# A change to a kernel

A Trainium2 kernel in Tile for eight cores. Each change is traced through the code before it is run; then its result is given, and at the end why.

## The inputs

From the reference program:

~~~python
D_MODEL = 1024
BATCH = 1
SEQ = 512
DEPTH = 2
GRID_W = 64
NA_HEADS = 8
NA_HEAD_DIM = 64
NA_WIN_ROWS = 8
NA_WIN_COLS = 16
NA_WIDTH = NA_HEADS * NA_HEAD_DIM
MLA_HEADS = 8
MLA_Q_RANK = 384
MLA_KV_RANK = 256
MLA_NOPE_DIM = 64
MLA_ROPE_DIM = 32
MLA_V_DIM = 64
MLA_WIDTH = MLA_HEADS * MLA_V_DIM
ROPE_BASE = 10000.0
Q_BLOCK = 128
N_EXPERTS = 16
EC_CAPACITY = 2
EXPERT_FF = 1024
PLE_DIM = 256
RMS_EPS = 1e-6
IN_SPLITS = [NA_WIDTH, NA_WIDTH, NA_WIDTH, MLA_Q_RANK, MLA_KV_RANK, MLA_ROPE_DIM, D_MODEL, D_MODEL]
IN_COLS = sum(IN_SPLITS)
IN_CUTS = [int(c) for c in np.cumsum(IN_SPLITS)[:-1]]
kernel_name = "hybrid_na_mla_ec_moe_encoder"
_drawn_inputs = setup_float32
def setup_float32(seed: int = 0) -> dict:
    key = jax.random.key(0)
    ks = jax.random.split(key, 24)
    def nrm(k, shape, scale):
        return jax.random.normal(k, shape, jnp.float32) * scale
    def gain(k, shape):
        return 1.0 + 0.01 * jax.random.normal(k, shape, jnp.float32)
    L, D = DEPTH, D_MODEL
    return {
        "x": nrm(ks[0], (BATCH, SEQ, D), 1.0),
        "p": nrm(ks[1], (DEPTH, BATCH, SEQ, PLE_DIM), 1.0),
        "norm_mix": gain(ks[2], (L, D)),
        "w_in": nrm(ks[3], (L, D, IN_COLS), D ** -0.5),
        "na_rpb": nrm(ks[4], (L, NA_HEADS, 2 * NA_WIN_ROWS - 1, 2 * NA_WIN_COLS - 1), 0.02),
        "mla_q_norm": gain(ks[5], (L, MLA_Q_RANK)),
        "mla_wq_up": nrm(ks[6], (L, MLA_Q_RANK, MLA_HEADS * (MLA_NOPE_DIM + MLA_ROPE_DIM)), MLA_Q_RANK ** -0.5),
        "mla_kv_norm": gain(ks[7], (L, MLA_KV_RANK)),
        "mla_wkv_up": nrm(ks[8], (L, MLA_KV_RANK, MLA_HEADS * (MLA_NOPE_DIM + MLA_V_DIM)), MLA_KV_RANK ** -0.5),
        "w_na_o": nrm(ks[9], (L, NA_WIDTH, D), NA_WIDTH ** -0.5),
        "w_mla_o": nrm(ks[10], (L, MLA_WIDTH, D), MLA_WIDTH ** -0.5),
        "w_out": nrm(ks[11], (L, D, D), D ** -0.5),
        "norm_moe": gain(ks[12], (L, D)),
        "w_router": nrm(ks[13], (L, D, N_EXPERTS), D ** -0.5),
        "moe_w1": nrm(ks[14], (L, N_EXPERTS, D, EXPERT_FF), D ** -0.5),
        "moe_w3": nrm(ks[15], (L, N_EXPERTS, D, EXPERT_FF), D ** -0.5),
        "moe_w2": nrm(ks[16], (L, N_EXPERTS, EXPERT_FF, D), EXPERT_FF ** -0.5),
        "norm_ple": gain(ks[17], (L, D)),
        "ple_gate_w": nrm(ks[18], (L, D, D), D ** -0.5),
        "ple_w": nrm(ks[19], (L, PLE_DIM, D), PLE_DIM ** -0.5),
        "norm_final": gain(ks[20], (D,)),
    }
def setup_float32(seed=0):
    import zlib
    import numpy as np
    out = dict(_drawn_inputs(seed))
    spreads = {}
    factors = {'norm_mix': 8.0,
     'na_rpb': 8.0,
     'mla_q_norm': 8.0,
     'mla_kv_norm': 8.0,
     'norm_moe': 4.176,
     'norm_ple': 185.445,
     'norm_final': 200.0}
    for name, (base, spread) in spreads.items():
        noise = np.random.default_rng([zlib.crc32(name.encode()), seed]).standard_normal(out[name].shape)
        drawn = base * np.exp(spread * noise) if base else spread * noise
        out[name] = __import__('jax').numpy.asarray(drawn.astype(out[name].dtype))
    for name, factor in factors.items():
        out[name] = (out[name] * factor).astype(out[name].dtype)
    return out
def setup_inputs():
    return {k: jnp.asarray(v).astype(jnp.bfloat16) for k, v in setup_float32(0).items()}
~~~

## The kernel

This version passes the check below. Parts that the changes do not touch are left out, as marked.

~~~python
import numpy as np
import ml_dtypes
import concourse.bass as bass
from concourse import mybir
BF = mybir.dt.bfloat16
F16 = mybir.dt.float16
F32 = mybir.dt.float32
A = mybir.AluOpType
AF = mybir.ActivationFunctionType
AX = mybir.AxisListType
CORES = ("core_a", "core_b", "hbm")
# ... lines 12 to 19 stand in the diff
        "x": (None, CORES, None),
        "p": (None, None, CORES, None),
        "na_rpb": (None, CORES, None, None),
# ... lines 23 to 28 left out
BLK_START = [0, 8, 24, 32]
KIND_OF_BLK = [0, 1, 1, 2]
KIND_DELTA = [0, -8, -16]
def _tables():
    t = {}
    t["ident"] = np.eye(128, dtype=np.float32)
    misc = np.zeros((128, 128), np.float32)
# ... lines 36 to 46 stand in the diff
        for qc in range(16):
            col = 16 * j + qc
# ... lines 49 to 77 left out
def kernel(tc, ins, outs):
    nc = tc.nc
    tabs = _tables()
    dram = {k: nc.inline_tensor(v, name="tab_" + k) for k, v in tabs.items()}
    pid = nc.sync.partition_id()
    rpb_pad = nc.dram_tensor("rpb_pad", [2, 15, 64], BF, kind="Internal")
    out = outs[0]
    with tc.sbuf_pool(name="const", bufs=1) as cp, tc.sbuf_pool(name="wts", bufs=1) as wp, \
            tc.sbuf_pool(name="work", bufs=1) as sp, tc.psum_pool(name="ps", bufs=8) as pp, \
            tc.manual_schedule(engines={E.PE, E.Activation, E.DVE, E.Pool, E.SP}):
        def psum():
            return pp.tile([128, 512], F32, name="bank", tag="bank")
        def t2(name, shape=(128, 8, 64), dt=F32):
            return sp.tile(list(shape), dt, name=name, tag="t2", bufs=NT2)
        ident = cp.tile([128, 128], F32, name="ident")
        identb = cp.tile([128, 128], BF, name="identb")
        identh = cp.tile([128, 128], F16, name="identh")
        misc = cp.tile([128, 128], F32, name="misc")
        thr = cp.tile([128, 15, 64], BF, name="thr")
        rope = cp.tile([128, 2, 64], F32, name="rope")
# ... lines 98 to 105 stand in the diff
        mhalf = cp.tile([64, 2], F32, name="mhalf")
        wrout = cp.tile([128, 2, 8, 16], BF, name="wrout")
        rpbs = cp.tile([15, 2, 64], BF, name="rpbs")
        bias_t = [cp.tile([128, 3, 256], BF, name=f"bias{i}") for i in range(2)]
# ... lines 110 to 122 left out
        def gated(d):
            if gate_ins[0] is not None:
                tc.add_manual_dep(d.ins, gate_ins[0], mybir.DependencyInfo(mybir.DependencyClass.Sync, mybir.DependencyReason.DATA), reason="pace")
        def wchunk(name, src, tag="w", bufs=NW, shape=(128, 8, 512)):
            t = wp.tile(list(shape), BF, name=name, tag=tag, bufs=bufs)
            gated(nc.sync.dma_start(out=t[:], in_=src))
            return t
# ... lines 130 to 148 stand in the diff
        def load_out(l):
            wo = kp(ins["w_out"][l])
            W[l]["out"] = [wchunk(f"wout{l}_{i}", wo[:, :, 512 * i:512 * i + 512]) for i in range(2)]
        def load_moe(l, e, names):
            d = W[l].setdefault(f"moe{e}", {})
            for n in names:
                src = kp(ins["moe_" + n][l, e])
                d[n] = [wchunk(f"{n}_{l}_{e}_{i}", src[:, :, 512 * i:512 * i + 512]) for i in range(2)]
        def load_ple(l):
            src = kp(ins["ple_gate_w"][l])
# ... lines 159 to 186 stand in the diff
        nc.vector.memset(bones[:], 0.0)
        nc.vector.memset(bones[0:64, 0:64], 1.0)
# ... lines 189 to 196 left out
        def split(src, shape, name, lo=True, scale=None):
            hi = sp.tile(shape, F16, name=name + "_hi", tag=name + "_hi")
            if scale is None:
                nc.scalar.copy(hi[:], src)
            else:
                nc.scalar.mul(hi[:], src, scale)
            if not lo:
                return [hi]
            lw = sp.tile(shape, F16, name=name + "_lo", tag=name + "_lo")
            if scale is None:
                nc.vector.tensor_sub(lw[:], src, hi[:])
            else:
                nc.vector.scalar_tensor_tensor(out=lw[:], in0=src, scalar=scale, in1=hi[:], op0=A.mult, op1=A.subtract)
            return [hi, lw]
        def col_rstd(reds, eps, name, between=None):
# ... lines 212 to 231 left out
        def rms_apply(xt, gain, lo=True, f32=False):
            sq, xg, h = t2("sq"), t2("xg"), t2("h")
            for v in HV:
                nc.scalar.activation(sq[:, v], xt[:, v], AF.Square)
            nc.gpsimd.tensor_tensor(out=xg[:], in0=xt[:], in1=gain.unsqueeze(2).to_broadcast([128, 8, 64]), op=A.mult)
            rs = col_rstd([[sq[:, k, :] for k in range(8)]], 1024.0 * EPS, "n")
            for v in HV:
                nc.vector.tensor_tensor(out=h[:, v], in0=xg[:, v], in1=rs.unsqueeze(1).to_broadcast([128, 4, 64]), op=A.mult)
            if f32:
                return h
            hi = sp.tile([128, 8, 64], F16, name="h_hi", tag="h_hi")
            for v in HV:
                nc.scalar.copy(hi[:, v], h[:, v])
            if not lo:
                return [hi]
            lw = sp.tile([128, 8, 64], F16, name="h_lo", tag="h_lo")
            for v in HV:
                nc.vector.tensor_sub(lw[:, v], h[:, v], hi[:, v])
            return [hi, lw]
        def accum(ps, pairs):
            n = len(pairs)
            for i, (lt, rt) in enumerate(pairs):
# ... lines 254 to 267 stand in the diff
            nc.tensor.transpose(psx[:, k, :], x_tok[:, k * 128:(k + 1) * 128], identb[0:64, 0:64])
        nc.vector.tensor_copy(xt[:], psx[:])
        psg = pp.tile([128, 66], BF, name="psg", tag="bank")
# ... lines 271 to 274 left out
        def gain(i, l):
            return g32[:, 16 * i + 8 * l:16 * i + 8 * l + 8]
# ... lines 277 to 281 left out
        def prep_qr(l):
            w = W[l]
            w["qr"] = sp.tile([128, 3, 8, 32], BF, name=f"wqr{l}", tag="wqr")
            qv = w["qup"][:].rearrange("p k (h c) -> p k h c", h=8)
            for s in range(2):
                for g in range(2):
                    o = 64 + 16 * g + 8 * (1 - s)
                    nc.gpsimd.tensor_copy(w["qr"][:, :, :, 16 * g + 8 * s:16 * g + 8 * s + 8], qv[:, :, :, o:o + 8])
        pT = cp.tile([128, 2, 2, 64], BF, name="pT")
        def late_setup():
            psp = pp.tile([128, 2, 2, 64], BF, name="psp", tag="bank")
            for l in range(2):
# ... lines 294 to 299 stand in the diff
                    o = 16 + KIND_DELTA[kind]
                    for kr in range(8):
                        accum(ps[:, kr * 32:kr * 32 + 32], [(onehot[:, ch, kr, :], gts[l][:, ch, o:o + 32]) for ch in range(2)])
# ... lines 303 to 428 stand in the diff
                pt = t2("P", (128, 512), PD)
                den = sp.tile([128, 1], F32, name="den", tag="den", bufs=6)
                nc.scalar.activation(pt[:, 0:n], ps[:, 0:n], AF.Exp, bias=nm[:], scale=1.0, accum_out=den[:])
# ... lines 432 to 448 left out
            def att_PV(i):
                ps_ov = psum()
                if i < 4:
                    accum(ps_ov[:, 0:64], [(PT_t[i][:, c * 128:c * 128 + 128], vn[:, 2 * i + c, :]) for c in range(2)])
                else:
# ... lines 454 to 468 stand in the diff
                res = [hi]
                for b in range(2):
                    nc.scalar.copy(hi[64 * b:64 * b + 64], rv[64 * b:64 * b + 64, :, b, :])
# ... lines 472 to 479 left out
                att_S(i)
            ps_vn, ps_vm = psum(), psum()
# ... lines 482 to 511 stand in the diff
            ps_y = psum()
            for half in range(2):
# ... lines 514 to 526 stand in the diff
                    nc.vector.scalar_tensor_tensor(out=ms[1][:, c], in0=mg[:, c], scalar=0.5, in1=ms[0][:, c], op0=A.mult, op1=A.subtract)
            x1 = sp.tile([128, 8, 64], F32, name="x1", tag="xt", bufs=2)
            ps_x = [psum(), psum()]
            for kh in range(2):
                for m in range(8):
                    c0 = (m % 4) * 128
# ... lines 533 to 546 left out
            re = sp.tile([128, 16], F32, name="re", tag="re")
            rsum = sp.tile([128, 1], F32, name="rsum", tag="rsum")
# ... lines 549 to 557 stand in the diff
                for k in range(4):
                    for b in (0, 64):
                        nc.tensor.matmul(ps[b:b + 64, k * 128:k * 128 + 128], h2s[q][:, k + b // 16, :], identh[:], start=True, stop=True)
                ps_h.append(ps)
            nc.scalar.copy(send_h[:, 0, :], ps_h[0][:])
            ac = sp.tile([128, 8, 1], F32, name="ac", tag="ac")
            nc.vector.tensor_scalar(out=ac[0:64, :, 0], in0=re[0:64, 0:16:2], scalar1=rr[0:64], scalar2=None, op0=A.mult)
# ... lines 565 to 584 stand in the diff
            ps_b = psum()
            nc.tensor.matmul(ps_b[:], bones[:], dg[:].rearrange("p a b -> p (a b)"), start=True, stop=True)
            warm(2)
            rowb = ps_b[:].rearrange("p (a b) -> p a b", a=8)
            rank = sp.tile([128, 8], F32, name="rank", tag="rank")
            junk = sp.tile([128, 8, 64], BF, name="junk", tag="junk")
# ... lines 591 to 615 stand in the diff
            nc.vector.tensor_copy(xs[0][:, 4:8, :], pg_[1])
            if nh > 1:
# ... lines 618 to 628 left out
            for e in range(2):
# ... lines 630 to 632 left out
                for n in ("w1", "w3"):
                    for m in range(8):
                        ps = pb["w1"] if n == "w1" else ps3[m // 4]
                        c0 = (m % 4) * 128
# ... lines 637 to 643 stand in the diff
                    nc.vector.scalar_tensor_tensor(out=th[:, c], in0=th[:, c], scalar=1.0, in1=pb["w1"][:, c], op0=A.add, op1=A.mult)
                for half in range(2):
                    c = slice(256 * half, 256 * half + 256)
# ... lines 647 to 653 left out
            for part in range(2):
                for n in range(2):
                    for i, (k, q) in enumerate(ksteps[part]):
                        for e in range(2):
                            nc.tensor.matmul(ps_z[n][64 * e:64 * e + 64, :], gs[e][q][:, k * 64:k * 64 + 64], w[f"moe{e}"]["w2"][n][:, k, :],
# ... lines 659 to 665 stand in the diff
                nc.scalar.activation(ys[0][:, c], ps_z[n][:], AF.Copy, scale=val[:])
                if nh > 1:
                    nc.vector.scalar_tensor_tensor(out=ys[1][:, c], in0=ps_z[n][:], scalar=val[:], in1=ys[0][:, c], op0=A.mult, op1=A.subtract)
            for i in range(2):
                for m in range(4 * i, 4 * i + 4):
# ... lines 671 to 673 left out
                    if two:
                        nc.scalar.copy(s4[i][:, :, 0, m % 4, :], pv)
                        nc.vector.tensor_tensor(out=s4[i][:, :, 1, m % 4, :], in0=pv, in1=s4[i][:, :, 0, m % 4, :], op=A.subtract)
                    elif m % 2:
# ... lines 678 to 694 stand in the diff
            warm(6)
            for i in range(2):
                ps = psum()
# ... lines 698 to 705 left out
            for half in range(2):
                c = slice(256 * half, 256 * half + 256)
                ps_pg = psum()
                for m in range(4):
                    accum(ps_pg[:, m * 64:m * 64 + 64], [(w["pg"][half][:, k, m * 128:m * 128 + 128], t[:, k, :]) for t in h3s for k in range(8)])
                nc.scalar.activation(tp[:, c], ps_pg[:, 0:256], AF.Tanh, scale=0.5)
# ... lines 712 to 717 stand in the diff
            nc.gpsimd.tensor_tensor(out=xg[:, v], in0=xt[:, v], in1=g32[:, 48:56][:, v].unsqueeze(2).to_broadcast([128, 4, 64]), op=A.mult)
        ps = psum()
# ... lines 720 to 725 left out
        fin = t2("fin", (64, 1024), BF)
        pst = []
        for n in range(2):
            ps = psum()
            for k in range(4):
                nc.tensor.transpose(ps[0:64, k * 128:k * 128 + 128], xg[:, 4 * n + k, :], ident[:])
# ... lines 732 to 742 stand in the diff
~~~

## The check

Each version is built for the chip and then run in the instruction-level simulator with its race detector on. The run must end, and the outputs must be finite and agree with the reference within bounds. A version can fail by a data race, a semaphore race, a deadlock, NaN or inf, wrong values, a read of memory that it has not written, or a refusal by the build. The simulator fills memory that was never written with NaN and refuses most reads of bytes that still belong to an earlier tile. Tile gives a tile its slot at its first write; tiles of one tag take their slots in the order in which the code first writes them, while other ready work may be reordered; a deadlock over slots is found when the kernel is built.

## Change 1, to the kernel above

~~~diff
--- before.py
+++ after.py
@@ -12,8 +12,8 @@
 GROUP = [list(range(8))]
 NEG = -30000.0
 EPS = 1e-6
-NT2 = 15
-NW = 10
+NT2 = 18
+NW = 8
 E = mybir.EngineType
 def input_shard_spec():
     return {
@@ -36,11 +36,6 @@
     misc[:, 0:64] = np.arange(64)[None, :]
     misc[:, 64:128] = (np.arange(64)[None, :] < (np.arange(128) % 64)[:, None]).astype(np.float32)
     t["misc"] = misc
-    tiny = -1.2e-38
-    thr = np.zeros((128, 15 * 64), np.float32)
-    thr[:, 0:448] = tiny
-    thr[:, 448:512] = misc[:, 64:128] * tiny
-    t["thr"] = thr.astype(ml_dtypes.bfloat16)
     t["identb"] = np.eye(128, dtype=np.float32).astype(ml_dtypes.bfloat16)
     mask = np.zeros((128, 3, 8, 32), np.float32)
     for kind, j in ((0, 0), (1, 1), (2, 3)):
@@ -98,8 +93,8 @@
         ones = cp.tile([128, 128], F32, name="ones")
         bones = cp.tile([128, 128], F32, name="bones")
         id2 = cp.tile([128, 64], BF, name="id2")
-        x_tok = cp.tile([64, 1024], BF, name="x_tok")
-        p_tok = cp.tile([64, 2, 256], BF, name="p_tok")
+        x_tok = t2("x_tok", (64, 1024), BF)
+        p_tok = t2("p_tok", (64, 2, 256), BF)
         grow = cp.tile([66, 128], BF, name="grow")
         g32 = cp.tile([128, 66], F32, name="g32")
         eps2 = cp.tile([64, 2], F32, name="eps2")
@@ -130,19 +125,24 @@
         W = [{}, {}]
         def kp(ap):
             return ap.rearrange("(k p) c -> p k c", p=128)
-        def load_pre(l):
+        def load_lat(l):
             w = W[l]
             win = kp(ins["w_in"][l])
             w["lat"] = wp.tile([128, 8, 704], BF, name=f"wlat{l}", tag="wlat", bufs=1)
             gated(nc.sync.dma_start(out=w["lat"][:, :, 0:672], in_=win[:, :, 1536:2208]))
-            w["q"] = wchunk(f"wq{l}", win[:, :, 0:512])
-            w["v"] = wchunk(f"wv{l}", win[:, :, 1024:1536])
+        def load_up(l):
+            w = W[l]
             w["qup"] = wchunk(f"wqup{l}", kp(ins["mla_wq_up"][l]), tag="wqup", bufs=1, shape=(128, 3, 768))
             w["kvup"] = wchunk(f"wkvup{l}", kp(ins["mla_wkv_up"][l]), tag="wkvup", bufs=1, shape=(128, 2, 1024))
-            w["k"] = wchunk(f"wk{l}", win[:, :, 512:1024])
-        def load_gates(l, g0, g1):
+        def load_heads(l):
+            w = W[l]
             win = kp(ins["w_in"][l])
-            W[l].setdefault("gate", []).extend(wchunk(f"wg{l}_{i}", win[:, :, 2208 + 512 * i:2720 + 512 * i]) for i in range(g0, g1))
+            w["nq"] = wp.tile([128, 8, 192], BF, name=f"wnq{l}", tag="wnq", bufs=1)
+            for i, o in enumerate((0, 1024, 512)):
+                gated(nc.sync.dma_start(out=w["nq"][:, :, 64 * i:64 * i + 64], in_=win[:, :, bass.ds(pid * 64 + o, 64)]))
+            w["g"] = wp.tile([128, 8, 256], BF, name=f"wg{l}", tag="wg", bufs=1)
+            for i in range(2):
+                gated(nc.sync.dma_start(out=w["g"][:, :, 128 * i:128 * i + 128], in_=win[:, :, bass.ds(pid * 128 + 2208 + 1024 * i, 128)]))
         def load_o(l):
             W[l]["oa"] = wchunk(f"woa{l}", kp(ins["w_na_o"][l]), shape=(128, 4, 1024))
             W[l]["ob"] = wchunk(f"wob{l}", kp(ins["w_mla_o"][l]), shape=(128, 4, 1024))
@@ -159,28 +159,30 @@
             W[l]["pw"] = wchunk(f"pw{l}", kp(ins["ple_w"][l]), tag="pw", bufs=1, shape=(128, 2, 1024))
             W[l]["pg"] = [wchunk(f"pg{l}_{i}", src[:, :, 512 * i:512 * i + 512]) for i in range(2)]
         nc.vector.memset(rpbs[:], 0.0)
-        load_pre(0)
+        nc.scalar.dma_start(out=rpbs[:, :, 16:47], in_=ins["na_rpb"][:, 0, :, :].rearrange("l a b -> a l b"))
+        load_lat(0)
+        load_up(0)
+        load_heads(0)
         for b in range(0, 128, 32):
             nc.sync.dma_start(out=rope[b:b + 32, :, :], in_=dram["rope"][bass.ds(pid, 1), :, :, :].rearrange("o d t c -> (o d) t c"))
-        nc.sync.dma_start(out=rpbs[:, :, 16:47], in_=ins["na_rpb"][:, 0, :, :].rearrange("l a b -> a l b"))
-        mask = sp.tile([128, 3, 256], BF, name="mask", tag="e8", bufs=4)
-        onehot = sp.tile([120, 2, 8, 128], BF, name="onehot", tag="e8", bufs=4)
-        nc.sync.dma_start(out=mask[:], in_=dram["mask"][:, :].rearrange("p (a b) -> p a b", a=3))
-        nc.sync.dma_start(out=onehot[:], in_=dram["onehot"][:, :].rearrange("p (a b c) -> p a b c", a=2, b=8))
-        nc.sync.dma_start(out=rpb_pad[:, :, :].rearrange("l a b -> a l b"), in_=rpbs[:])
-        load_gates(0, 0, 2)
         gts = []
-        for l in range(2):
-            gt = sp.tile([120, 2, 48], BF, name="gt", tag="gt", bufs=2)
-            for ch in range(2):
-                src = bass.AP(rpb_pad[:, :, :].tensor, l * 960 + ch * 8, [[64, 15], [1, 8], [1, 48]])
-                nc.sync.dma_start(out=gt[:, ch, :], in_=src)
-            gts.append(gt)
-        nc.sync.dma_start(out=misc[:], in_=dram["misc"][:, :])
-        nc.sync.dma_start(out=thr[:].rearrange("p a b -> p (a b)"), in_=dram["thr"][:, :])
-        for l in range(2):
-            nc.sync.dma_start(out=p_tok[:, l, :], in_=ins["p"][l, 0, :, :])
-            nc.sync.dma_start(out=wrout[:, l], in_=ins["w_router"][l].rearrange("(k p) e -> p k e", p=128))
+        mask = sp.tile([128, 3, 256], BF, name="mask", tag="e4", bufs=3)
+        onehot = sp.tile([120, 2, 8, 128], BF, name="onehot", tag="e4", bufs=3)
+        def load_consts():
+            nc.sync.dma_start(out=rpb_pad[:, :, :].rearrange("l a b -> a l b"), in_=rpbs[:])
+            gated(nc.sync.dma_start(out=mask[:], in_=dram["mask"][:, :].rearrange("p (a b) -> p a b", a=3)))
+            gated(nc.sync.dma_start(out=onehot[:], in_=dram["onehot"][:, :].rearrange("p (a b c) -> p a b c", a=2, b=8)))
+            for l in range(2):
+                gt = sp.tile([120, 2, 48], BF, name="gt", tag="gt", bufs=2)
+                for ch in range(2):
+                    src = bass.AP(rpb_pad[:, :, :].tensor, l * 960 + ch * 8, [[64, 15], [1, 8], [1, 48]])
+                    nc.sync.dma_start(out=gt[:, ch, :], in_=src)
+                gts.append(gt)
+            for l in range(2):
+                gated(nc.sync.dma_start(out=p_tok[:, l, :], in_=ins["p"][l, 0, :, :]))
+            gated(nc.sync.dma_start(out=misc[:], in_=dram["misc"][:, :]))
+            for l in range(2):
+                gated(nc.sync.dma_start(out=wrout[:, l], in_=ins["w_router"][l].rearrange("(k p) e -> p k e", p=128)))
         nc.vector.memset(mhalf[:], -0.5)
         nc.vector.memset(eps2[:, 0:1], 384.0 * EPS)
         nc.vector.memset(eps2[:, 1:2], 256.0 * EPS)
@@ -254,14 +256,11 @@
                 nc.tensor.matmul(ps, lt, rt, start=(i == 0), stop=(i == n - 1))
         def mark():
             gate_ins[0] = nc.gpsimd.memset(gatew[0:1, 0:1], 0.0).ins.name
-        def exchange(items, gate=False):
-            with tc.collective(replica_groups=GROUP, shared_outs=[d for d, _, _, _ in items], sems=len(items)) as cc:
-                for (d, s_, pat, kind), sem in zip(items, cc.sems):
-                    cc.remote_dma_broadcast_einops(d, s_, remote_sem=sem, **{kind: pat})
-                if gate:
-                    mark()
-                for (d, s_, pat, kind), sem in zip(items, cc.sems):
-                    cc.wait_inc(sem, 16, acquire=[d])
+        def coll(outs):
+            cm = tc.collective(replica_groups=GROUP, shared_outs=outs, sems=len(outs))
+            return cm, cm.__enter__()
+        def close(cm):
+            cm.__exit__(None, None, None)
         xt = sp.tile([128, 8, 64], F32, name="xt0", tag="xt", bufs=2)
         psx = pp.tile([128, 8, 64], BF, name="psx", tag="bank")
         for k in range(8):
@@ -294,6 +293,9 @@
                 for k in range(2):
                     nc.tensor.transpose(psp[:, l, k, :], p_tok[:, l, k * 128:(k + 1) * 128], identb[0:64, 0:64])
             nc.vector.tensor_copy(pT[:], psp[:])
+            nc.vector.memset(thr[:, 0:7, :], -1.2e-38)
+            nc.vector.tensor_scalar(out=thr[:, 7, :], in0=misc[:, 64:128], scalar1=-1.2e-38, scalar2=None, op0=A.mult)
+            nc.vector.memset(thr[:, 8:15, :], 0.0)
             for l in range(2):
                 for kind in range(3):
                     ps = psum()
@@ -303,126 +305,129 @@
                     nc.vector.tensor_add(bias_t[l][:, kind, :], ps[:, 0:256], mask[:, kind, :])
         nc.vector.tensor_add(id2[:], identb[:, 0:64], identb[:, 64:128])
         v8 = lambda ap: ap.rearrange("p (h t) -> p h t", h=8)
-        def gate_mm(l, hs, chunks):
-            for ch in chunks:
-                g, m = ch // 8, ch % 8
-                if m == 0:
-                    tgs[g] = (psum(), t2(f"tg{g}", (128, 512)))
-                ps, t = tgs[g]
-                c0 = (m % 4) * 128
-                accum(ps[:, m * 64:m * 64 + 64], [(W[l]["gate"][2 * g + m // 4][:, k, c0:c0 + 128], t_[:, k, :]) for t_ in hs for k in range(8)])
-                if m % 4 == 3:
-                    c = slice(64 * (m - 3), 64 * m + 64)
-                    nc.scalar.activation(t[:, c], ps[:, c], AF.Tanh, scale=0.5)
         for l in range(2):
             w = W[l]
             two = l == 0
+            hall = [sp.tile([128, 8, 8, 64], F16, name=f"hall{q}", tag="e8", bufs=4) for q in range(2)]
+            recv = sp.tile([128, 2, 8, 64], F32, name="recv", tag="e4", bufs=3)
+            cm, cc = coll([hall[0][:], hall[1][:], recv[:]])
+            hs = rms_apply(xt, gain(0, l))
+            for q in range(2):
+                cc.remote_dma_broadcast_einops(hall[q][:].rearrange("p r k t -> p r (k t)"), hs[q][:].rearrange("p k t -> p (k t)"), remote_sem=cc.sems[q], repeat="R p f -> S p R f")
+            mark()
             if l == 0:
-                hs = rms_apply(xt, gain(0, l))
+                load_consts()
                 prep_kr(0)
             else:
-                hs = rms_apply(xt, gain(0, l))
-            tgs = [None, None]
+                load_moe(1, 0, ("w1",))
             def proj(ps, wt, c0, c1):
                 accum(ps, [(wt[:, k, c0:c1], t[:, k, :]) for t in hs for k in range(8)])
-            send = sp.tile([128, 8, 4, 64], F32, name="send", tag="e8", bufs=4)
-            sv = send[:].rearrange("p (i b) f t -> p i b f t", b=2)
-            nc.gpsimd.memset(send[96:128, :, 2:4, :], 0.0)
+            send = sp.tile([128, 8, 2, 64], F32, name="send", tag="e4", bufs=3)
             ps_lat = psum()
             for m in range(5):
                 proj(ps_lat[:, m * 64:m * 64 + 64], w["lat"], m * 128, m * 128 + 128)
-            lsq = sp.tile([128, 5, 64], F32, name="lsq", tag="lsq")
+            ps_kr = psum()
+            proj(ps_kr[64:128, 0:64], w["lat"], 640, 704)
+            lsq = t2("lsq", (128, 5, 64))
             nc.scalar.activation(lsq[:].rearrange("p a b -> p (a b)"), ps_lat[:, 0:320], AF.Square)
-            lx = sp.tile([128, 5, 64], F32, name="lx", tag="lx")
+            lx = t2("lx", (128, 5, 64))
             for a, b, o in ((0, 3, 56 + 3 * l), (3, 5, 62 + 2 * l)):
                 nc.vector.tensor_tensor(out=lx[:, a:b], in0=ps_lat[:, a * 64:b * 64].rearrange("p (a b) -> p a b", a=b - a),
                                         in1=g32[:, o:o + b - a].unsqueeze(2).to_broadcast([128, b - a, 64]), op=A.mult)
-            v4 = lambda ap: ap.rearrange("p (h t) -> p h t", h=4)
-            def pairs(n):
-                ps = psum()
-                for i in range(4):
-                    proj(ps[:, i * 64:i * 64 + 64], w[n], i * 128, i * 128 + 128)
-                return ps
-            ps_q = pairs("q")
-            def mid():
-                ps_v = pairs("v")
-                for b in range(2):
-                    nc.scalar.copy(sv[64:128, :, b, 0, :], v4(ps_v[64 * b:64 * b + 64, 0:256]))
-                ps_kr = psum()
-                proj(ps_kr[64:128, 0:64], w["lat"], 640, 704)
-                return ps_kr
-            for b in range(2):
-                nc.scalar.copy(sv[0:64, :, b, 0, :], v4(ps_q[64 * b:64 * b + 64, 0:256]))
-            hold = []
-            if l == 0:
-                prep_qr(0)
-            lrs = col_rstd([[lsq[:, k, :] for k in range(3)], [lsq[:, k, :] for k in range(3, 5)]], eps2[:], "l", between=lambda: hold.append(mid()))
-            ps_kr = hold[0]
-            lh = sp.tile([128, 5, 64], F32, name="lh", tag="lh")
-            nc.vector.tensor_tensor(out=lh[:, 0:3], in0=lx[:, 0:3], in1=lrs[:, 0:64].unsqueeze(1).to_broadcast([128, 3, 64]), op=A.mult)
-            nc.vector.tensor_tensor(out=lh[:, 3:5], in0=lx[:, 3:5], in1=lrs[:, 64:128].unsqueeze(1).to_broadcast([128, 2, 64]), op=A.mult)
-            ls = split(lh[:], [128, 5, 64], "lat")
             C, Sn = rope[:, 0:1, :], rope[:, 1:2, :]
             kt = sp.tile([128, 2, 64], F32, name="kt", tag="kt")
             for b, (o, cs_) in enumerate(((64, C), (96, Sn))):
                 nc.vector.tensor_tensor(out=kt[64:96, b], in0=ps_kr[o:o + 32, 0:64], in1=cs_[o:o + 32, 0, :], op=A.mult)
-            nc.gpsimd.tensor_tensor(out=send[64:96, :, 3, :], in0=kt[64:96, 0:1, :].to_broadcast([32, 8, 64]),
+            ps_qv, ps_k = psum(), psum()
+            def qv(q):
+                for k in range(8):
+                    nc.tensor.matmul(ps_qv[:], w["nq"][:, k, 0:128], hall[q][:, :, k, :], start=(q == 0 and k == 0), stop=(q == 1 and k == 7))
+            def mid():
+                if l == 0:
+                    prep_qr(0)
+                for q in range(2):
+                    cc.wait_inc(cc.sems[q], 16, acquire=[hall[q][:]])
+                qv(0)
+            lrs = col_rstd([[lsq[:, k, :] for k in range(3)], [lsq[:, k, :] for k in range(3, 5)]], eps2[:], "l", between=mid)
+            nc.gpsimd.tensor_tensor(out=send[64:96, :, 1, :], in0=kt[64:96, 0:1, :].to_broadcast([32, 8, 64]),
                                     in1=kt[64:96, 1:2, :].to_broadcast([32, 8, 64]), op=A.add)
-            ps_k = pairs("k")
+            lh = t2("lh", (128, 5, 64))
+            nc.vector.tensor_tensor(out=lh[:, 0:3], in0=lx[:, 0:3], in1=lrs[:, 0:64].unsqueeze(1).to_broadcast([128, 3, 64]), op=A.mult)
+            nc.vector.tensor_tensor(out=lh[:, 3:5], in0=lx[:, 3:5], in1=lrs[:, 64:128].unsqueeze(1).to_broadcast([128, 2, 64]), op=A.mult)
+            ls = split(lh[:], [128, 5, 64], "lat")
             ps_mq, ps_qr, ps_kv = psum(), psum(), psum()
-            for hh in range(8):
-                accum(ps_mq[0:96, hh * 64:hh * 64 + 64], [(w["qup"][:, k, hh * 96:hh * 96 + 96], t[:, k, :]) for t in ls for k in range(3)])
             for g in range(2):
                 accum(ps_qr[:, g * 64:g * 64 + 64], [(w["qr"][:, k, 4 * g:4 * g + 4, :].rearrange("p a b -> p (a b)"), t[:, k, :]) for t in ls for k in range(3)])
             for hh in range(8):
+                accum(ps_mq[0:96, hh * 64:hh * 64 + 64], [(w["qup"][:, k, hh * 96:hh * 96 + 96], t[:, k, :]) for t in ls for k in range(3)])
+            for hh in range(8):
                 accum(ps_kv[:, hh * 64:hh * 64 + 64], [(w["kvup"][:, k, hh * 128:hh * 128 + 128], t[:, 3 + k, :]) for t in ls for k in range(2)])
-            for b in range(2):
-                nc.scalar.copy(sv[0:64, :, b, 1, :], v4(ps_k[64 * b:64 * b + 64, 0:256]))
             rt = [t2(f"rt{i}") for i in range(2)]
-            nc.vector.tensor_tensor(out=rt[0][64:96], in0=v8(ps_mq[64:96, :]), in1=C[64:96].to_broadcast([32, 8, 64]), op=A.mult)
-            nc.scalar.copy(send[0:64, :, 2, :], v8(ps_mq[0:64, :]))
             for j in range(4):
                 nc.vector.tensor_tensor(out=rt[1][64:96].rearrange("p (g j) t -> p j g t", j=4)[:, j], in0=ps_qr[32 * j:32 * j + 32, 0:128].rearrange("p (g t) -> p g t", g=2),
                                         in1=Sn[32 * j:32 * j + 32].to_broadcast([32, 2, 64]), op=A.mult)
-            nc.gpsimd.tensor_tensor(out=send[64:96, :, 2, :], in0=rt[0][64:96], in1=rt[1][64:96], op=A.add)
-            nc.scalar.copy(send[0:64, :, 3, :], v8(ps_kv[0:64, :]))
-            nc.vector.tensor_copy(send[64:128, :, 1, :], v8(ps_kv[64:128, :]))
-            recv = sp.tile([128, 4, 8, 64], F32, name="recv", tag="e8", bufs=4)
-            exchange([(recv[:], send[:], "R p S f c -> S p f R c", "rearrange")], gate=True)
+            nc.vector.tensor_tensor(out=rt[0][64:96], in0=v8(ps_mq[64:96, :]), in1=C[64:96].to_broadcast([32, 8, 64]), op=A.mult)
+            nc.scalar.copy(send[0:64, :, 0, :], v8(ps_mq[0:64, :]))
+            nc.vector.tensor_tensor(out=send[64:96, :, 0, :], in0=rt[0][64:96], in1=rt[1][64:96], op=A.add)
+            nc.scalar.copy(send[0:64, :, 1, :], v8(ps_kv[0:64, :]))
+            nc.vector.tensor_copy(send[96:128, :, 0, :], v8(ps_kv[64:96, :]))
+            nc.scalar.copy(send[96:128, :, 1, :], v8(ps_kv[96:128, :]))
+            cc.remote_dma_broadcast_einops(recv[:], send[:], remote_sem=cc.sems[2], rearrange="R p S f c -> S p f R c")
+            mark()
+            cc.wait_inc(cc.sems[2], 16, acquire=[recv[:]])
+            close(cm)
             if l == 0:
-                load_gates(0, 2, 4)
                 load_o(0)
                 load_out(0)
-                late_setup()
-                gate_mm(0, hs, range(4))
+                load_moe(0, 0, ("w1",))
             else:
                 load_moe(1, 0, ("w3",))
                 load_moe(1, 1, ("w1",))
-                gate_mm(1, hs, range(8))
+            qv(1)
+            for k in range(8):
+                for q in range(2):
+                    nc.tensor.matmul(ps_k[64 * q:64 * q + 64, :], w["nq"][:, k, 128:192], hall[q][:, :, k, :], start=(k == 0), stop=(k == 7))
+            if l == 0:
+                late_setup()
             qn = t2("qn", (64, 4, 8, 16))
             qm = t2("qm", (96, 4, 8, 16))
             vb = [t2(f"vb{i}", (128, 2, 8, 32)) for i in range(2)]
-            nc.vector.tensor_scalar(out=qn[:], in0=recv[0:64, 0, :, :].rearrange("p r (j c) -> p j r c", j=4), scalar1=0.125, scalar2=None, op0=A.mult)
-            nc.scalar.mul(qm[:], recv[0:96, 2, :, :].rearrange("p r (j c) -> p j r c", j=4), float(96.0 ** -0.5))
+            kl, kn = t2("kl", (64, 512)), t2("kn", (64, 8, 64))
+            nc.vector.tensor_scalar(out=qn[:], in0=ps_qv[0:64, :].rearrange("p (r j c) -> p j r c", r=8, j=4), scalar1=0.125, scalar2=None, op0=A.mult)
             for j in range(4):
-                cpy = nc.gpsimd.tensor_copy if j % 2 else nc.vector.tensor_copy
-                cpy(vb[j // 2][64:128, j % 2], recv[64:128, 0, :, BLK_START[j]:BLK_START[j] + 32])
+                cpy = nc.scalar.copy if j % 2 else nc.vector.tensor_copy
+                cpy(vb[j // 2][64:128, j % 2], ps_qv[64:128, :].rearrange("p (r c) -> p r c", r=8)[:, :, BLK_START[j]:BLK_START[j] + 32])
+            nc.scalar.copy(kl[:], ps_k[64:128, :])
+            nc.vector.tensor_add(kn[:].rearrange("p r c -> p (r c)"), ps_k[0:64, :], kl[:])
+            nc.scalar.mul(qm[:], recv[0:96, 0, :, :].rearrange("p r (j c) -> p j r c", j=4), float(96.0 ** -0.5))
             PD = F32 if two else F16
             idp = ident if two else identh
             vn = t2("vn", (128, 8, 64), PD)
             vm = sp.tile([128, 4, 64], PD, name="vm", tag="vm")
-            vmsrc = recv[64:128, 1, :, :].rearrange("p r c -> p (r c)")
             osa = t2("osa", (128, 4, 2, 64))
             osbm = t2("osbm", (128, 4, 2, 64))
+            r2 = {"a": t2("recv2a"), "b": t2("recv2b")}
+            tsend = sp.tile([128, 8, 2, 64], F32, name="tsend", tag="e4", bufs=3)
+            trecv = sp.tile([128, 2, 8, 64], F32, name="trecv", tag="e4", bufs=3)
+            cm, cc = coll([r2["a"][:], r2["b"][:], trecv[:]])
+            ps_gate = {}
+            def gate_mm(steps):
+                for st in steps:
+                    g, q, k = st // 16, (st // 8) % 2, st % 8
+                    if st % 16 == 0:
+                        ps_gate[g] = psum()
+                    nc.tensor.matmul(ps_gate[g][:], w["g"][:, k, 128 * g:128 * g + 128], hall[q][:, :, k, :], start=(st % 16 == 0), stop=(st % 16 == 15))
+                    if st % 16 == 15:
+                        nc.scalar.activation(tsend[:, :, g, :], v8(ps_gate[g][:]), AF.Tanh, scale=0.5)
             S_ps, P_t, R_d, PT_t = {}, {}, {}, {}
             def att_S(i):
                 ps = psum()
                 S_ps[i] = ps
                 if i < 4:
-                    nc.tensor.matmul(ps[:, 0:256], qn[:, i].rearrange("p a b -> p (a b)"), recv[0:64, 1, :, BLK_START[i]:BLK_START[i] + 32], start=True, stop=False)
+                    nc.tensor.matmul(ps[:, 0:256], qn[:, i].rearrange("p a b -> p (a b)"), kn[:, :, BLK_START[i]:BLK_START[i] + 32], start=True, stop=False)
                     nc.tensor.matmul(ps[:, 0:256], identb[:], bias_t[l][:, KIND_OF_BLK[i], :], start=False, stop=True)
                 else:
-                    nc.tensor.matmul(ps[:], qm[:, i - 4].rearrange("p a b -> p (a b)"), recv[0:96, 3, :, :].rearrange("p r c -> p (r c)"), start=True, stop=True)
+                    nc.tensor.matmul(ps[:], qm[:, i - 4].rearrange("p a b -> p (a b)"), recv[0:96, 1, :, :].rearrange("p r c -> p (r c)"), start=True, stop=True)
                 n = 256 if i < 4 else 512
                 nm = sp.tile([128, 1], F32, name="nm", tag="nm", bufs=6)
                 nc.vector.tensor_reduce(out=nm[:], in_=ps[:, 0:n], op=A.max, axis=AX.X, negate=True)
@@ -454,15 +459,14 @@
                     accum(ps_ov[:, 0:64], [(PT_t[i][:, c * 128:c * 128 + 128], vm[:, c, :]) for c in range(4)])
                 dst = osa[:, i] if i < 4 else osbm[:, i - 4]
                 nc.vector.tensor_scalar(out=dst, in0=ps_ov[:, 0:64].unsqueeze(1).to_broadcast([128, 2, 64]), scalar1=R_d[i][0][:], scalar2=None, op0=A.mult)
-            s2, r2, osp = {}, {}, {}
+            s2, osp = {}, {}
             def att_out(n, src):
                 ps_ot = psum()
                 for j in range(4):
                     nc.tensor.transpose(ps_ot[:, j * 128:j * 128 + 128], src[:, j].rearrange("p a b -> p (a b)"), ident[:])
                 s2[n] = t2("send2" + n)
                 nc.vector.tensor_copy(s2[n][:].rearrange("p r (j c) -> p r j c", j=4), ps_ot[:].rearrange("p (j r c) -> p r j c", j=4, r=8))
-                r2[n] = t2("recv2" + n)
-                exchange([(r2[n][:], s2[n][:], "R p S c -> S p R c", "rearrange")], gate=(n == "b"))
+                cc.remote_dma_broadcast_einops(r2[n][:], s2[n][:], remote_sem=cc.sems["ab".index(n)], rearrange="R p S c -> S p R c")
             def o_split(n):
                 hi = sp.tile([128, 4, 64], F16, name=f"o{n}_hi", tag=f"o{n}_hi")
                 rv = r2[n][:].rearrange("p (a b) c -> p a b c", b=2)
@@ -482,30 +486,36 @@
             for j in range(8):
                 nc.tensor.transpose(ps_vn[:, j * 64:j * 64 + 64], vb[j // 4][64:128, (j // 2) % 2, 4 * (j % 2):4 * (j % 2) + 4, :].rearrange("p a b -> p (a b)"), ident[64:128, 64:128])
             for j in range(4):
-                nc.tensor.transpose(ps_vm[:, j * 64:j * 64 + 64], vmsrc[:, j * 128:j * 128 + 128], ident[64:128, 64:128])
+                for f in range(2):
+                    nc.tensor.transpose(ps_vm[:, j * 64 + 32 * f:j * 64 + 32 * f + 32], recv[96:128, f, 2 * j:2 * j + 2, :].rearrange("p r c -> p (r c)"), ident[96:128, 96:128])
             nc.vector.tensor_copy(vn[:].rearrange("p a b -> p (a b)"), ps_vn[:])
             nc.vector.tensor_copy(vm[:].rearrange("p a b -> p (a b)"), ps_vm[:, 0:256])
             for i in range(8):
                 att_T(i)
                 if i + 4 < 8:
                     att_S(i + 4)
-                if i >= 4:
-                    c0 = (4 if two else 8) + 2 * (i - 4)
-                    gate_mm(l, hs, range(c0, c0 + 2))
+                gate_mm(range(6 * i, min(6 * i + 6, 32)))
                 if i:
                     att_PV(i - 1)
                 if i == 5:
                     att_out("a", osa)
+                    cc.remote_dma_broadcast_einops(trecv[:], tsend[:], remote_sem=cc.sems[2], rearrange="R p S g c -> S p g R c")
             att_PV(7)
             att_out("b", osbm)
+            mark()
+            for i, t in ((0, r2["a"]), (2, trecv), (1, r2["b"])):
+                cc.wait_inc(cc.sems[i], 16, acquire=[t[:]])
+            close(cm)
+            nh = 2 if two else 1
+            rec_h = [sp.tile([128, 8, 512], F16, name=f"rec_h{q}", tag="e8", bufs=4) for q in range(nh)]
+            rec_c = sp.tile([128, 8, 1], F32, name="rec_c", tag="rec_c")
+            cm, cc = coll([rec_c[:]] + [t[:] for t in rec_h])
             if l == 0:
-                load_moe(0, 0, ("w1", "w3"))
+                load_moe(0, 0, ("w3",))
                 load_moe(0, 1, ("w1",))
             else:
                 load_moe(1, 1, ("w3",))
             osp["a"] = o_split("a")
-            if two:
-                gate_mm(0, hs, range(12, 16))
             def y_mm(n, ps, half):
                 for m in range(4 * half, 4 * half + 4):
                     accum(ps[:, m * 64:m * 64 + 64], [(w["o" + n][:, k, m * 128:m * 128 + 128], t[:, k, :]) for t in osp[n] for k in range(4)])
@@ -514,13 +524,13 @@
                 y_mm("a", ps_y, half)
             ma, mb, mg = t2("ma", (128, 512)), t2("mb", (128, 512)), t2("mg", (128, 512))
             osp["b"] = o_split("b")
-            nc.vector.scalar_tensor_tensor(out=ma[:], in0=tgs[0][1][:], scalar=1.0, in1=ps_y[:], op0=A.add, op1=A.mult)
+            nc.vector.scalar_tensor_tensor(out=ma[:], in0=trecv[:, 0].rearrange("p r c -> p (r c)"), scalar=1.0, in1=ps_y[:], op0=A.add, op1=A.mult)
             ms = [sp.tile([128, 512], F16, name=f"m_{q}", tag=f"m_{q}") for q in range(2 if two else 1)]
             ps_y = [psum(), psum()]
             for half in range(2):
                 c = slice(256 * half, 256 * half + 256)
                 y_mm("b", ps_y[half], half)
-                nc.vector.scalar_tensor_tensor(out=mb[:, c], in0=tgs[1][1][:, c], scalar=1.0, in1=ps_y[half][:, c], op0=A.add, op1=A.mult)
+                nc.vector.scalar_tensor_tensor(out=mb[:, c], in0=trecv[:, 1].rearrange("p r c -> p (r c)")[:, c], scalar=1.0, in1=ps_y[half][:, c], op0=A.add, op1=A.mult)
                 nc.vector.tensor_add(mg[:, c], ma[:, c], mb[:, c])
                 nc.scalar.mul(ms[0][:, c], mg[:, c], 0.5)
                 if two:
@@ -549,9 +559,7 @@
             nc.scalar.activation(re[:], ps_r[:, 0:16], AF.Exp, bias=rm[:], scale=1.0, accum_out=rsum[:])
             rr = sp.tile([128, 1], F32, name="rr", tag="rr")
             nc.vector.reciprocal(rr[:], rsum[:])
-            nh = 2 if two else 1
             send_h = t2("send_h", (128, 2, 512), F16)
-            rec_h = [sp.tile([128, 8, 512], F16, name=f"rec_h{q}", tag="e8", bufs=4) for q in range(nh)]
             ps_h = []
             for q in range(nh):
                 ps = psum()
@@ -565,20 +573,29 @@
             nc.vector.tensor_scalar(out=ac[64:128, :, 0], in0=re[64:128, 1:16:2], scalar1=rr[64:128], scalar2=None, op0=A.mult)
             if two:
                 nc.vector.tensor_copy(send_h[:, 1, :], ps_h[1][:])
-            rec_c = sp.tile([128, 8, 1], F32, name="rec_c", tag="rec_c")
-            exchange([(rec_c[:], ac[:], "R p S c -> S p R c", "rearrange")] +
-                     [(rec_h[q][:], send_h[:, q, :], "R p f -> S p R f", "repeat") for q in range(nh)], gate=True)
+            cc.remote_dma_broadcast_einops(rec_c[:], ac[:], remote_sem=cc.sems[0], rearrange="R p S c -> S p R c")
+            for q in range(nh):
+                cc.remote_dma_broadcast_einops(rec_h[q][:], send_h[:, q, :], remote_sem=cc.sems[1 + q], repeat="R p f -> S p R f")
+            mark()
+            cc.wait_inc(cc.sems[0], 16, acquire=[rec_c[:]])
+            for q in range(nh):
+                cc.wait_inc(cc.sems[1 + q], 16, acquire=[rec_h[q][:]])
+            close(cm)
             if l == 0:
                 load_moe(0, 1, ("w3",))
                 load_moe(0, 0, ("w2",))
                 load_moe(0, 1, ("w2",))
                 load_ple(0)
-                load_pre(1)
+                load_lat(1)
+                load_up(1)
+                load_heads(1)
             else:
                 load_moe(1, 0, ("w2",))
                 load_moe(1, 1, ("w2",))
                 load_ple(1)
             warm(6)
+            r4 = [sp.tile([128, 8, nh, 4, 64], F16, name=f"r4{i}", tag="e8", bufs=4) for i in range(2)]
+            cm, cc = coll([t[:] for t in r4])
             colv = rec_c[:, :, 0]
             dg = t2("dg")
             nc.vector.tensor_tensor(out=dg[:], in0=id2[:].unsqueeze(1).to_broadcast([128, 8, 64]), in1=colv.unsqueeze(2).to_broadcast([128, 8, 64]), op=A.mult)
@@ -591,25 +608,32 @@
             disp = t2("disp", (128, 8, 2, 64), F16)
             ps_g = [psum(), psum()]
             rk = sp.tile([128, 4, 2, 2], F32, name="rk", tag="rk")
-            for g in range(4):
-                for r in (2 * g, 2 * g + 1):
-                    nc.vector.scalar_tensor_tensor(out=junk[:], in0=rowb, scalar=rec_c[:, r, :], in1=thr[:, 7 - r:15 - r, :],
-                                                   op0=A.subtract, op1=A.is_gt, accum_out=rank[:, r:r + 1])
-                ps_rk = psum()
-                for e in range(2):
-                    sel = ident[:, 64 * e:64 * e + 64]
-                    for b in (0, 64):
-                        nc.tensor.matmul(ps_rk[b:b + 64, 2 * e:2 * e + 2], sel, rank[:, 2 * g:2 * g + 2], start=True, stop=True)
-                nc.scalar.copy(rk[:, g].rearrange("p a b -> p (a b)"), ps_rk[:, 0:4])
+            def disp_e(g, e):
                 for r in range(2):
-                    for e in range(2):
-                        nc.gpsimd.tensor_scalar(out=disp[:, 2 * g + r, e, :], in0=misc[:, 0:64], scalar1=rk[:, g, e, r:r + 1], scalar2=None, op0=A.is_equal)
+                    eng = nc.vector if e else nc.gpsimd
+                    eng.tensor_scalar(out=disp[:, 2 * g + r, e, :], in0=misc[:, 0:64], scalar1=rk[:, g, e, r:r + 1], scalar2=None, op0=A.is_equal)
+            def gather(g):
                 for r in (2 * g, 2 * g + 1):
                     for q in range(nh):
                         for k in range(4):
                             for b in (0, 64):
                                 nc.tensor.matmul(ps_g[b // 64][:, k * 128:k * 128 + 128], rec_h[q][b:b + 64, r, k * 128:k * 128 + 128],
                                                  disp[b:b + 64, r].rearrange("p a b -> p (a b)"), start=(r == 0 and q == 0 and k == 0), stop=(r == 7 and q == nh - 1 and k == 3))
+            for g in range(5):
+                if g < 4:
+                    for r in (2 * g, 2 * g + 1):
+                        nc.vector.scalar_tensor_tensor(out=junk[:], in0=rowb, scalar=rec_c[:, r, :], in1=thr[:, 7 - r:15 - r, :],
+                                                       op0=A.subtract, op1=A.is_gt, accum_out=rank[:, r:r + 1])
+                    ps_rk = psum()
+                    for e in range(2):
+                        sel = ident[:, 64 * e:64 * e + 64]
+                        for b in (0, 64):
+                            nc.tensor.matmul(ps_rk[b:b + 64, 2 * e:2 * e + 2], sel, rank[:, 2 * g:2 * g + 2], start=True, stop=True)
+                    nc.scalar.copy(rk[:, g].rearrange("p a b -> p (a b)"), ps_rk[:, 0:4])
+                    disp_e(g, 0)
+                if g:
+                    disp_e(g - 1, 1)
+                    gather(g - 1)
             xs = [t2(f"xs{q}", (128, 8, 128), F16) for q in range(nh)]
             pg_ = [ps_g[hb][:].rearrange("p (k s) -> p k s", k=4) for hb in range(2)]
             nc.scalar.copy(xs[0][:, 0:4, :], pg_[0])
@@ -637,7 +661,7 @@
                         accum(ps[:, m * 64:m * 64 + 64], [(w[f"moe{e}"][n][m // 4][:, k, c0:c0 + 128], t[:, k, 64 * e:64 * e + 64]) for t in xs for k in range(8)])
                 th = t2("th", (128, 512))
                 gg = t2("gg", (128, 512))
-                gq = [sp.tile([128, 512], F16, name=f"g{e}_{q}", tag=f"g{e}_{q}") for q in range(nh)]
+                gq = [sp.tile([128, 512], F16, name=f"g{e}_{q}", tag=(("h_hi", "h_lo"), ("m_0", "m_1"))[e][q]) for q in range(nh)]
                 for half in range(2):
                     c = slice(256 * half, 256 * half + 256)
                     nc.scalar.activation(th[:, c], pb["w1"][:, c], AF.Tanh, scale=0.5)
@@ -659,7 +683,6 @@
                                              start=(part == 0 and i == 0), stop=(part == 1 and i == len(ksteps[1]) - 1))
             ys = [t2(f"ys{q}", (128, 1024), F16) for q in range(nh)]
             s4 = [sp.tile([128, 8, nh, 4, 64], F16, name=f"s4{i}", tag="e8", bufs=4) for i in range(2)]
-            r4 = [sp.tile([128, 8, nh, 4, 64], F16, name=f"r4{i}", tag="e8", bufs=4) for i in range(2)]
             x2 = sp.tile([128, 8, 64], F32, name="x2", tag="xt", bufs=2)
             for n in range(2):
                 c = slice(512 * n, 512 * n + 512)
@@ -678,17 +701,15 @@
                         nc.scalar.copy(s4[i][:, :, 0, m % 4, :], pv)
                     else:
                         nc.vector.tensor_copy(s4[i][:, :, 0, m % 4, :], pv)
-            with tc.collective(replica_groups=GROUP, shared_outs=[t[:] for t in r4], sems=2) as cc:
-                for i in range(2):
-                    cc.remote_dma_broadcast_einops(r4[i][:], s4[i][:], remote_sem=cc.sems[i], rearrange="R p S h m c -> S p R h m c")
-                mark()
-                for i in range(2):
-                    cc.wait_inc(cc.sems[i], 16, acquire=[r4[i][:]])
+            for i in range(2):
+                cc.remote_dma_broadcast_einops(r4[i][:], s4[i][:], remote_sem=cc.sems[i], rearrange="R p S h m c -> S p R h m c")
+            mark()
+            for i in range(2):
+                cc.wait_inc(cc.sems[i], 16, acquire=[r4[i][:]])
+            close(cm)
             if l == 0:
-                load_gates(1, 0, 4)
                 load_o(1)
                 load_out(1)
-                load_moe(1, 0, ("w1",))
             ps_pw = psum()
             for m in range(8):
                 accum(ps_pw[:, m * 64:m * 64 + 64], [(w["pw"][:, k, m * 128:m * 128 + 128], pT[:, l, k, :]) for k in range(2)])
@@ -712,6 +733,8 @@
                 nc.vector.scalar_tensor_tensor(out=tp[:, c], in0=tp[:, c], scalar=1.0, in1=ps_pw[:, c], op0=A.add, op1=A.mult)
                 nc.vector.scalar_tensor_tensor(out=x3[:, HV[half]].rearrange("p a b -> p (a b)"), in0=tp[:, c], scalar=0.5, in1=x2[:, HV[half]].rearrange("p a b -> p (a b)"), op0=A.mult, op1=A.add)
             xt = x3
+        every = [sp.tile([64, 8, 512], BF, name=f"every{n}", tag="e8", bufs=4) for n in range(2)]
+        cm, cc = coll([t[:] for t in every])
         sq, xg = t2("sq"), t2("xg")
         for v in HV:
             nc.scalar.activation(sq[:, v], xt[:, v], AF.Square)
@@ -732,11 +755,10 @@
             pst.append(ps)
         nc.scalar.activation(fin[:, 0:512], pst[0][0:64, :], AF.Copy, scale=rsd[:])
         nc.vector.tensor_scalar(out=fin[:, 512:1024], in0=pst[1][0:64, :], scalar1=rsd[:], scalar2=None, op0=A.mult)
-        every = [sp.tile([64, 8, 512], BF, name=f"every{n}", tag="e8", bufs=4) for n in range(2)]
-        with tc.collective(replica_groups=GROUP, shared_outs=[t[:] for t in every], sems=2) as cc:
-            for n in range(2):
-                cc.remote_dma_broadcast_einops(every[n][:], fin[:, 512 * n:512 * n + 512], remote_sem=cc.sems[n], repeat="R p f -> S p R f")
-            for n in range(2):
-                cc.wait_inc(cc.sems[n], 16, acquire=[every[n][:]])
+        for n in range(2):
+            cc.remote_dma_broadcast_einops(every[n][:], fin[:, 512 * n:512 * n + 512], remote_sem=cc.sems[n], repeat="R p f -> S p R f")
+        for n in range(2):
+            cc.wait_inc(cc.sems[n], 16, acquire=[every[n][:]])
+        close(cm)
         for n in range(2):
             nc.sync.dma_start(out=out[0, :, 512 * n:512 * n + 512].rearrange("(r c) f -> c r f", c=64), in_=every[n][:])
~~~

### Trace

1. The diff, hunk by hunk.
 - `NT2` 15→18, `NW` 10→8.
 - The `thr` table leaves DRAM.
 - `x_tok` and `p_tok` move to tag `t2`.
 - `load_pre` and `load_gates` become `load_lat`, `load_up`, `load_heads`, with per-core slices in `wnq` and `wg`.
 - `mask` and `onehot` move from tag `e8` (4 slots) to `e4` (3 slots); their DMAs move into `load_consts()`.
 - `exchange` becomes `coll`/`close`, opened early.
 - `thr` is built in `late_setup`.
 - Layer start: `hall` (`e8`), `recv` and `send` (`e4`), three semaphores, `ps_qv`, `ps_k`.
 - Attention: `kl`, `kn`, `tsend`, `trecv` (`e4`), `ps_gate`.
 - `vm` comes from `recv[96:128]`.
 - `rec_h`, `r4` and `every` are opened early; the dispatch loop is skewed; `g{e}_{q}` takes tags `h_*` and `m_*`.

2. `thr`. The old table had tiny in columns 0:448 (7 rows of 64), the masked row at 448:512, then zeros. The new one has `thr[:, 0:7]` tiny, `thr[:, 7]` = `misc[:, 64:128]` × tiny, `thr[:, 8:15]` zero. The rows are the same. -1.2e-38 lies above the smallest normal in magnitude. `misc` is loaded by `load_consts` before `late_setup`. Closed.

3. `t2` tiles. `x_tok` is (64,1024) BF, 2048 bytes, and the slot of (128,8,64) F32 is 2048 bytes. In attention the long-lived ones are qn, qm, vb0, vb1, kn, vn, osa, osbm, r2a, r2b: ten of 18, leaving eight for P, its transposes and `s2`. The lines that make `PT_t` are left out. No fault shows.

4. Tag `w` with 8 slots. Layer 0 in order: oa, ob, out×2, m0w1×2, m0w3×2 fill slots 1 to 8; m1w1 takes 1, 2 after `y_mm`; m1w3 takes 3, 4 after `w_out`; m0w2 takes 5, 6; m1w2 takes 7, 8; pg takes 1, 2. Layer 1: oa, ob take 3, 4; out and m0w1 take the four slots 5 to 8; m0w3 1, 2; m1w1 needs 3, 4, held by oa and ob until `y_mm`. Could that SP wait hold up the "a" and "b" sends? The pacing mark is a `nc.gpsimd.memset` placed after the sends, which suggests that they do not sit on SP, and no other SP load stands between it and `y_mm`. No cycle is seen in the printed lines.

5. Projection. `nq` has q at 0:64, v at 64:128, k at 128:192. `ps_qv` gets M=128, N=8·64=512 columns, one bank, with `start` at q=0,k=0 and `stop` at q=1,k=7 in `qv(1)`. `ps_k` puts q=0 on partitions 0:64 and q=1 on 64:128, each group with its own `start`. The Trainium skill's PSUM page clears written bits only over the quadrants that the matmul writes, so the halves are independent. `kl` copies the upper half to partitions 0:64 and `kn` adds the two. The `vector` add takes one PSUM and one SBUF input, both from partition 0. Legal.

6. V of MLA. `ps_kv[64:96]` goes to `send[96:128, :, 0]` and `ps_kv[96:128]` to `send[96:128, :, 1]`. The transposes read f=0 and f=1 into columns 64j+32f. The 64 value columns come back in order. `send[0:96]` is fully written: 0:64 by `scalar`, 64:96 by the two adds. Every byte of `send` has a writer.

7. Tag `e8`, 4 slots. hall×2, rec_h×2, then r4×2 on the slots of hall, whose last readers are `gate_mm` steps (32 steps, ended at i=5), then s4×2 on those of rec_h after the gathers. Layer 1 has hall×2, rec_h, r4×2 (one on a slot of hall), s4×2. Each waits only for earlier work.

8. Dispatch. g=0 makes rank, `rk` and e=0; g=1 makes its own, then `disp_e(0, 1)` and `gather(0)`; g=4 does `disp_e(3, 1)` and `gather(3)`. Each gather has both halves of `disp`. `start` is at r=0, `stop` at r=7. Correct.

9. Tag `e4`, `bufs=3`, layer 0. Before, the `e8` tag with `bufs=4` held mask, onehot, send and recv at once. Now the order is `coll([hall[0][:], hall[1][:], recv[:]])`, then `load_consts()` writes `mask` and `onehot`, then `send` is first written by `nc.gpsimd.tensor_tensor(out=send[64:96, :, 1, :]`. Which are live? `mask` is last read by `nc.vector.tensor_add(bias_t[l][:, kind, :], ps[:, 0:256], mask[:, kind, :])`, and `onehot` by the matmuls beside it, both in `late_setup()`. That call stands after all writes of `send`, the send itself and `close(cm)`. So four tiles of this tag overlap on three slots.

10. Does the overlap close on itself? Case one: `recv` takes its slot when the collective opens, since peers are told there that it may be written. Then recv, mask and onehot fill the tag and `send` waits for a release in `late_setup`. Under `manual_schedule` DVE runs in written order, and `nc.vector.tensor_copy(send[96:128, :, 0, :], ...)` stands before the `tensor_add` that frees `mask`. ACT too is stopped at `nc.scalar.copy(send[0:64, :, 0, :], ...)`. That is a cycle for `mask`, and likely one for `onehot` too, whose last readers are on PE. Case two: `recv` takes its slot only at the remote write. Then mask, onehot and send hold the three, and the remote write waits for `late_setup`, whose PE and DVE work reads `p_tok`, `misc`, `gts` and `hall`-fed queues but not `recv`; that could go on. The printed lines name `recv` as a shared output at entry, which favours case one.

11. Layer 1 of the same tag: recv and send; then `trecv` on opening, `tsend` on the slot of `send`. Three live at most, so that layer fits. Only layer 0 overflows.

12. Tags `h_hi`, `h_lo`, `m_0`, `m_1` for the expert halves: (128,512) F16 is 1024 bytes, as are the earlier users, which are read before. Closed.

13. Weighing. Numerics, banks and tags `w`, `e8` and `t2` trace clean. The `e4` tag has four overlapping tiles on three slots, and with the output claimed at entry `send` waits for a reader queued behind its own writers. It would be found as a slot deadlock at build. The doubt is when the collective claims `recv`. The forecast is a deadlock.

Verdict before the run: it deadlocks (chance of passing: 40 in 100).

### Result

The version deadlocked.

~~~text
concourse.bass_interp.DeadlockException: Deadlock detected!
Tile send_244 (needed by I-381, InstTensorTensor from kernel.py::352) is waiting for a slot of tag 'e4' of pool 'work' (bufs=3); all of that tag's slots are held by mask_160, onehot_161, recv_191.
Tile bank_598 (needed by I-599, InstMatmult from kernel.py::256) is waiting for a slot of tag 'bank' (without tag= or offset=, a tile's tag is its name) of pool 'ps' (bufs=8); all of that tag's slots are held by bank_351, bank_352, bank_389, bank_391, bank_544, bank_562, bank_580, psp_535.
If the tiles on a line above must be live at the same time, raise bufs= for their tag or give some of them another tag.
Core 0, ins I-493, InstTensorCopy from kernel.py::372 deadlocked waiting for instruction I-491, InstTensorCopy from kernel.py::370 to start in instruction I-493
Core 0, ins I-494, InstTensorCopy from kernel.py::373 deadlocked waiting for instruction I-493, InstTensorCopy from kernel.py::372 to complete in instruction I-494
Core 0, ins I-494, InstTensorCopy from kernel.py::373 deadlocked waiting for instruction I-492, InstTensorTensor from kernel.py::371 to start in instruction I-494
Core 0, ins I-495, InstTensorCopy from kernel.py::374 deadlocked waiting for instruction I-494, InstTensorCopy from kernel.py::373 to complete in instruction I-495
Core 0, ins I-495, InstTensorCopy from kernel.py::374 deadlocked waiting for instruction I-493, InstTensorCopy from kernel.py::372 to start in instruction I-495
Core 0, ins I-496, InstRemoteDMABroadcastHostgenTriggerAnt from kernel.py::375 deadlocked waiting for instruction I-495, InstTensorCopy from kernel.py::374 to complete in instruction I-496
Core 0, ins I-496, InstRemoteDMABroadcastHostgenTriggerAnt from kernel.py::375 deadlocked waiting for instruction I-381, InstTensorTensor from kernel.py::352 to complete in instruction I-496
[cut]
~~~

## Trying a fix

Steps 9 and 10 found it, case one: the tag e4 line names mask_160, onehot_161 and recv_191 as holders and send_244 as the waiter. The bank line is part of the same cycle: psp_535 and the later banks wait on the stopped DVE. mask needs 1536 bytes, so a t2 slot fits.

~~~diff
--- before.py
+++ after.py
@@ -167,5 +167,5 @@
             nc.sync.dma_start(out=rope[b:b + 32, :, :], in_=dram["rope"][bass.ds(pid, 1), :, :, :].rearrange("o d t c -> (o d) t c"))
         gts = []
-        mask = sp.tile([128, 3, 256], BF, name="mask", tag="e4", bufs=3)
+        mask = t2("mask", (128, 3, 256), BF)
         onehot = sp.tile([120, 2, 8, 128], BF, name="onehot", tag="e4", bufs=3)
         def load_consts():
~~~

Tag e4 then holds recv, onehot and send before late_setup, three on three slots. Tag t2 gains one tile, with x_tok, p_tok, sq, xg, h, lsq, lx, lh and two rt tiles: eleven of 18 printed even if none is freed. No space is added. The bank line should clear once DVE moves. The main risk is a second fault in later code that no run has reached. Chance of passing: 72 in 100.

The patched version passed the check.

The pass confirms that the slot cycle is gone and that the `bank` waits went with it; the patched version was not run on a chip. The patch cures the fault and keeps every part of the change. It gives up one `t2` slot from the first write of `mask` to `late_setup()`. The count of eleven takes in printed tiles only. `bufs=4` for `e4`, which costs 4096 bytes more per partition, was not run.

## Why change 1 failed

A tile gets its slot at its first write, and a slot comes free only after the last use of the tile in it. A wait for a slot is therefore a cycle when every tile that holds a slot of the tag has a last reader that cannot run before the new tile is written, whether through an engine's written order or through a chain of waits. Here the last reader of `mask` stands on DVE behind a write of `send`. The last matmuls on `onehot` wait for a bank that the same DVE must free. The readers of `recv` wait for the remote write whose source is `send`. The first half is the check's statement; the build's message, which names the holders, fits the second. Before the change, four `e8` slots held all four tiles, so `send` never waited for `late_setup()`.

On a chip. The build stops while the instructions are being ordered, so no program exists and nothing reaches a chip.

The trace in hindsight. The forecast was right, and steps 9 and 10 decided it. Step 10's opening doubt, when the collective claims `recv`, is settled by the message: case one occurred, case two did not. That choice was a guess from `recv` standing as a shared output at entry. Unsupported, step 13: "Numerics, banks and tags `w`, `e8` and `t2` trace clean"; the slots of tag `bank` were never counted. The pass without any change to a bank shows only that the eight held banks needed no cure of their own. False, step 4: "no other SP load stands between it and `y_mm`"; in layer 1 `load_moe(1, 1, ("w3",))` stands there. Step 4 also rested on where SP waits sit, and step 3 on left-out lines. The patched version leaves tag `w` as it is and puts one more tile in `t2`, so neither tag was a fault.

To carry over. When tiles are moved to a tag with fewer slots, or a receive buffer is opened earlier, list the tiles of that tag live at each first write. If they fill the slots, find whether at least one of them can be read for the last time without waiting, directly or through other waits, for the new tile.
